# A change to a kernel

A Trainium2 kernel in raw Bass. Each change is traced through the code before it is run; then its result is given, and at the end why.

## The inputs

From the reference program:

~~~python
D_MODEL = 1024
BATCH = 1
SEQ = 1024
DEPTH = 2
DEC_BATCH = 8
DEC_SEQ = 1
PAST_LEN = 4096
PAGE_SIZE = 128
N_EVEN = (DEPTH + 1) // 2
N_ODD = DEPTH // 2
N_MOD = 6
EPS = 1e-6
NEG = -1e30
CONV_CH = D_MODEL // 2
CONV_W = 3
HG_WIDTH = D_MODEL // 2
HG_DK = 128
HG_HEADS = HG_WIDTH // HG_DK
HG_CHUNK = 64
EVEN_SPLITS = (CONV_CH, 2 * CONV_CH, 3 * CONV_CH, 3 * CONV_CH + HG_WIDTH,
               3 * CONV_CH + 2 * HG_WIDTH, 3 * CONV_CH + 3 * HG_WIDTH)
EVEN_IN = 3 * CONV_CH + 4 * HG_WIDTH
EVEN_OUT = CONV_CH + HG_WIDTH
MLA_HEADS = 8
NOPE = 128
ROPE_D = 64
V_D = 128
Q_LORA = 384
KV_LORA = 256
ROPE_THETA = 10000.0
MLA_SCALE = (NOPE + ROPE_D) ** -0.5
Q_BLOCK = 128
D_FF = ((8 * D_MODEL // 3 + 255) // 256) * 256
kernel_name = 'hybrid_conv_hgrn2_mla_adaln_decode_step'
F32 = jnp.float32
~~~

The reference program's inputs, by name, type and shape:

~~~text
x_prompt: float32 [1, 1024, 1024]
x_sample: float32 [8, 1, 1024]
c_prompt: float32 [1, 1024]
c_sample: float32 [8, 1024]
cache_conv: float32 [1, 8, 2, 512]
state_hgrn: float32 [1, 8, 4, 128, 128]
cache_ckv: float32 [1, 320, 128, 256]
cache_krope: float32 [1, 320, 128, 64]
page_table: int32 [8, 32]
w_ada: float32 [2, 1024, 6144]
b_ada: float32 [2, 6144]
norm_mix: float32 [2, 1024]
norm_ffn: float32 [2, 1024]
w_in_even: float32 [1, 1024, 3584]
conv_w: float32 [1, 3, 512]
hg_lb_logits: float32 [1, 512]
hg_gnorm: float32 [1, 128]
w_out_even: float32 [1, 1024, 1024]
w_dqkv: float32 [1, 1024, 704]
q_norm: float32 [1, 384]
w_uq: float32 [1, 384, 1536]
kv_norm: float32 [1, 256]
w_uk: float32 [1, 256, 8, 128]
w_uv: float32 [1, 256, 8, 128]
w_o: float32 [1, 1024, 1024]
w_gu: float32 [2, 1024, 5632]
w_down: float32 [2, 2816, 1024]
norm_final: float32 [1024]
~~~

## The kernel

This version passes the check below. Parts that the changes do not touch are left out, as marked.

~~~python
from contextlib import ExitStack
import concourse.bass as bass
import numpy as np
from concourse import mybir
F = mybir.dt.float32
R = mybir.dt.float32r
I32 = mybir.dt.int32
ACT = mybir.ActivationFunctionType
ALU = mybir.AluOpType
AX = mybir.AxisListType
RMAX = bass.bass_isa.ReduceOp.max
P = 128
D = 1024
KT = D // P
T = 1024
NS = 8
N = T + NS
# ... lines 18 to 20 left out
TB = T // P
EPS = 1e-6
CG = 4
GC = P // CG
NEG = -1e30
HEADS = 4
CH = 64
# ... lines 28 to 35 left out
ROPE = 64
HR = ROPE // 2
CT = 2
QT = 3
MLA_SCALE = (P + ROPE) ** -0.5
# ... lines 41 to 45 left out
PIECES = [(d, h * NBL // 2, NBL // 2) for d in range(4) for h in range(2)] + [(d, 0, NBL) for d in range(4, BL)]
AW = 256
ADA_SHIFT_SCALE = 2 * KT // 2
ADA_MIX = 3 * KT // 2
ADA_LAYER = 6 * KT // 2
EARLY_BANKS = (4, 5, 0, 1)
# ... lines 52 to 74 left out
HI_MIX, HI_OUT, HI_FFN0, HI_LAT, HI_CQ, HI_CKV, HI_FFN1 = (NC * n for n in (0, KT, 2 * KT, 3 * KT, 4 * KT, 4 * KT + QT, 4 * KT + QT + CT))
# ... lines 76 to 97 left out
def unit(u):
    d, small = divmod(u, 2)
    return (d % 2, d // 2, True) if small else (d % 2, TB - 1 - d // 2, False)
class InOrder:
# ... lines 102 to 114 left out
    def enter_from(self, i, per, first):
        self.start, self.per = self.base + self.n, per
        self.base, self.n = i * per + (self.start - first * per), 0
# ... lines 118 to 124 left out
def trunk(nc, x_prompt, x_sample, c_prompt, c_sample, cache_conv, state_hgrn, cache_ckv, cache_krope,
# ... lines 126 to 130 left out
    with ctx:
# ... lines 132 to 135 left out
        xT = sb("xT", [P, KT, N])
# ... lines 137 to 142 left out
        ident = sb("ident", [P, P])
# ... lines 144 to 150 left out
        siluc = sb("siluc", [P, KT, 1 + NS])
# ... lines 152 to 162 left out
        used = {}
        def lay(stage, name, shape, dt=F):
            at = used.get(stage, 0)
            used[stage] = at + int(np.prod(shape[1:])) * 4 + 31 & ~31
            assert used[stage] <= ARENA, (name, used[stage], ARENA)
            return nc.alloc_sbuf_tensor_at(name, shape, dt, offset=at0 + at)
        b_adaT = vec0[:, 0:96].rearrange("p (l i) -> p l i", l=2)
        gT = vec0[:, 96:128].rearrange("p (s l k) -> p s l k", s=2, l=2)
        finT = vec1[:, 0:8]
        convT = vec1[:, 8:20].rearrange("p (w j) -> p w j", w=3)
        gnT = vec1[:, 20:21]
        qnT = vec1[:, 21:24]
        kvnT = vec1[:, 24:26]
# ... lines 176 to 184 stand in the diff
        rows2 = lay("set", "rows2", [64, P])
        hf = lay("mix", "hf", [P, N])
        hk = lay("mix", "hk", [P, N])
        hq = lay("mix", "hq", [P, N])
        hv = lay("mix", "hv", [P, N])
        ug = lay("mix", "ug", [P, N + 2])
# ... lines 191 to 209 left out
        sil = [lay("ffn", f"sil{c}", [P, CW]) for c in range(NC)]
        NH = 6
        used["high"] = 4 * most * N * 2 - NH * CW * 4
        htmp = [lay("high", f"htmp{b}", [P, CW]) for b in range(NH)]
        atmp = [lay("ffn", f"atmp{c}", [P, CW]) for c in range(NC)]
        used["norm"] = used["ffn"]
# ... lines 216 to 221 stand in the diff
        acc_late = [lay("late", f"accl{c}", [P, CW]) for c in range(NC)]
        kr = lay("keep", "kr", [P, N])
        rc = lay("keep", "rc", [P, N])
        rsn = lay("keep", "rsn", [P, N])
        sw = [lay("keep", f"sw{c}", [P, CW]) for c in range(NC)]
        os32 = lay("keep", "os32", [P, MH, NS])
# ... lines 228 to 248 left out
        used["lat"] = used["pair"] = used["tail"] = used["keep"]
        qn = lay("lat", "qn", [P, 2, N])
        used["ckv"] = used["lat"]
        acc_ckv = [lay("ckv", f"acck{c}", [P, CW]) for c in range(NC)]
        qr = lay("lat", "qr", [P, N])
        used["pair"] = used["lat"]
        ckv32 = lay("lat", "ckv32", [P, CT, N])
        wukw = lay("lat", "wukw", [P, CT, MH * P])
        used["kv"] = used["lat"]
        used["lat"] = max(used["lat"], 4 * most * N * 2)
# ... lines 259 to 268 left out
        assert used["pair"] <= used["kv"]
        kn = lay("kv", "kn", [P, 2, N])
        vv = lay("kv", "vv", [P, TB, 2 * P])
        used["tok"] = used["kv"]
        quarter("kv", 3)
        assert used["kv"] <= used["late0"]
# ... lines 275 to 292 left out
        adae = [nc.alloc_sbuf_tensor_at(f"adae{i}", [P, KT, 2 * AW], F, offset=w_at - (2 - i // 2) * KT * N * 4 + i % 2 * 2 * KT * AW * 4)
                for i in range(ADA_SHIFT_SCALE // 2)]
        UQ = MH * (P + ROPE)
        wuqw = [free_h[:, 0:UQ], free_h[:, UQ:2 * UQ], free_l[:, 0:UQ]]
        used["own"] = 0
        wow = [lay("own", f"wow{w}", [P, MH, AW]) for w in range(2)]
        used["own"] = max(used["own"], used["keep"])
        wow += [lay("own", f"wow{w}", [P, MH, AW]) for w in range(2, 4)]
        assert used["own"] <= used["high"] - NH * CW * 4
        used["tail"] = used["kv"] - 2 * 5120 - 8192 - 8256
        wuvw = lay("tail", "wuvw", [P, CT, MH * P])
        own = lay("tail", "own", [P, D])
        ytok = [lay("fin", f"ytok{b}", [P, D]) for b in range(2)]
# ... lines 306 to 308 left out
        w34 = ctx.enter_context(nc.psum_tensor("bank34", [P, 1024], F))
        w56 = ctx.enter_context(nc.psum_tensor("bank56", [P, 1024], F))
        b7 = ctx.enter_context(nc.psum_tensor("bank7", [P, 512], F))
        bank = [t[:] for t in low] + [w[:, 512 * j:512 * j + 512] for w in (w34, w56) for j in range(2)] + [b7[:]]
        sbank = [w34, w56]
        vecs_loaded, ident_ready = map(sem, ("vecs_loaded", "ident_ready"))
        x_loaded = [sem(f"x_loaded{i}") for i in range(2)]
        ssq_ready, rtok_ready = map(sem, ("ssq_ready", "rtok_ready"))
        vec_bank, vec_ready, xt_bank, xt_dve = map(sem, ("vec_bank", "vec_ready", "xt_bank", "xt_dve"))
        ada_part = sem("ada_part")
        siluc_ready, ada_used, ada_copied, ada_back, ada_bank, mod_ready = map(
            sem, ("siluc_ready", "ada_used", "ada_copied", "ada_back", "ada_bank", "mod_ready"))
# ... lines 321 to 328 left out
        hi_ready, lo_ready = sem("hi_ready"), sem("lo_ready")
# ... lines 330 to 371 left out
        def _(sp):
            def load(g, b, dst, src):
                sp.wait_ge(w_split, g + 1)
                sp.sem_inc(turns, 1)
                sp.dma_start(dst, src).then_inc(w_loaded[b], 32)
            def load_ada(l, a, b):
                sp.wait_ge(ada_used, a + ADA_LAYER * l + 1)
# ... lines 379 to 392 stand in the diff
            def head_weights(s):
                load(G_IN + s, s % 2, wst[s % 2][:], win[:, :, Z_ORDER[s % 7], s // 7, :])
            def mixer():
                for h in range(HEADS):
                    for u in range(7):
                        if h > 0 or u > 1:
                            head_weights(7 * h + u)
                        if h == 0 and u == 3:
                            for a in range(ADA_SHIFT_SCALE + 2, ADA_MIX):
# ... lines 402 to 407 left out
            def out_proj():
# ... lines 409 to 411 left out
                for p, (k0, k1_) in enumerate(X_PARTS):
                    sp.wait_ge(lo_ready, HI_OUT + ROWS0 * (NC - 1) + k1_ if k1_ < KT else HI_FFN0)
                    sp.dma_start(xT[:, k0:k1_, :], x_rest[:, k0:k1_, :]).then_inc(x_back[p], 16)
# ... lines 415 to 449 left out
            def pair_weights(r, first, end):
# ... lines 451 to 455 left out
                for u in range(first, end):
# ... lines 457 to 459 left out
                    elif u == 2:
# ... lines 461 to 465 left out
                    elif u < 5:
                        load(g + u, b, wst[b][:, 0:CT, :], wk[:, :, bass.ds(r, 1), u - 3, :].rearrange("p k o m -> p k (o m)"))
                    elif u == 5:
# ... lines 469 to 482 left out
            def tokens_out(first, end):
                for i in range(first, end):
                    b = i % 4
                    rows = P if i < TB else NS
# ... lines 487 to 489 left out
                    sp.dma_start(dst_c, ctok[b][0:rows, 0:CT * P]).then_inc(tk_saved[b], 16)
                    sp.dma_start(dst_r, ctok[b][0:rows, CT * P:PW]).then_inc(tk_saved[b], 16)
# ... lines 492 to 521 left out
            def final():
                sp.wait_ge(conv_out, 1)
                for dst, r0, n in ((conv_prompt.rearrange("o b w (j p) -> (o b w j) p", p=P), 0, 8),
                                   (conv_sample.rearrange("o n w (j p) -> (o n w j) p", p=P), 8, 64)):
                    sp.dma_start(dst, crow[r0:r0 + n, :]).then_inc(saved, 16)
                for i in range(TB + 1):
                    b = i % 2
                    sp.wait_ge(yt_out[b], 2 * (i // 2) + 2)
                    dst = y_prompt[0, i * P:(i + 1) * P, :] if i < TB else y_sample.rearrange("n o d -> (n o) d")
                    sp.dma_start(dst, ytok[b][0:P if i < TB else NS, :]).then_inc(yt_saved[b], 16)
# ... lines 532 to 537 left out
            for b in range(2):
                sp.sem_inc(ada_loaded[b], 16 * ADA_SHIFT_SCALE // 2)
# ... lines 540 to 550 left out
        def _(pool):
# ... lines 552 to 576 left out
            def model_lows(hi0):
                for c in range(NC):
                    w = CW if c < NC - 1 else LASTP
                    for k in range(KT):
                        pool.wait_ge(hi_ready, hi0 + KT * c + k + 1)
# ... lines 582 to 612 left out
            def ffn(l, g0, hi0, after):
                model_lows(hi0)
                g = g0
                for f0, n in FFN_CHUNKS:
# ... lines 617 to 628 left out
                    if f0 + n == FT:
                        split_and_add(g, after)
# ... lines 631 to 699 left out
        def _(act):
            def high(dst, src, ready=hi_ready):
                nc.scalar.copy(dst, src).then_inc(ready, 1)
            def square(inst, k, c, src):
                if k == 0:
                    dst = acc_of[inst][c]
                else:
# ... lines 707 to 709 left out
                    dst = sq[j % 2]
                w = src.shape[-1]
                nc.scalar.activation(dst[:, 0:w], src, ACT.Square).then_inc(sq_ready, 1)
            def model_squares(inst, ready):
                for k in range(KT):
                    for c in range(NC):
                        ready(k, c)
                        square(inst, k, c, xT[:, k, cols(c)])
            def root(inst, c, scale):
                act.wait_ge(ss_ready, NC * inst + c + 1)
# ... lines 720 to 729 stand in the diff
                    nc.scalar.activation(h[:, 0:w], h[:, 0:w], ACT.Identity, bias=shift).then_inc(hi_ready, 1)
            def sample_highs(inst):
                act.wait_ge(us_ready, SAMPLE_NORM[inst] + 1)
                nc.scalar.copy(hh[:, :, T:N], us[:]).then_inc(ush_ready, 1)
            def model_norm(inst, ht0, which):
                root(inst, 0, 1.0 / D)
                late = inst == 5
                for c in range(NC):
                    if c + 1 < NC and not (late and c == 1):
                        root(inst, c + 1, 1.0 / D)
                    model_highs(ht0, which, c)
                    if late and c == 1:
                        root(inst, c + 1, 1.0 / D)
                sample_highs(inst)
            def ada_rows(a, b):
                act.wait_ge(ada_used, a + 1 + 2)
                act.wait_ge(ada_back, a + 1)
                nc.scalar.copy(adar[:], bank[4 + b][:, 0:AW]).then_inc(ada_copied, 1)
            def updated(g):
                return lambda k, c: act.wait_ge(bank_free[c], g + k + 2)
            def setup():
                for dst, src in ((rows1[26:34, :], c_prompt.rearrange("o (i p) -> (o i) p", p=P)),
                                 (rows1[34:98, :], c_sample.rearrange("n (i p) -> (n i) p", p=P)),
                                 (rows0[0:96, :], b_ada.rearrange("l (i p) -> (l i) p", p=P)),
                                 (rows0[96:112, :], norm_mix.rearrange("l (i p) -> (l i) p", p=P)),
                                 (rows0[112:128, :], norm_ffn.rearrange("l (i p) -> (l i) p", p=P)),
                                 (rows1[0:8, :], norm_final.rearrange("(i p) -> i p", p=P)),
                                 (rows1[8:20, :], conv_w.rearrange("o w (j p) -> (o w j) p", p=P)),
                                 (rows1[20:21, :], hg_gnorm),
                                 (rows1[21:24, :], q_norm.rearrange("o (i p) -> (o i) p", p=P)),
                                 (rows1[24:26, :], kv_norm.rearrange("o (i p) -> (o i) p", p=P)),
# ... lines 761 to 787 stand in the diff
                nc.scalar.activation(hk[:, cols(c)], bank[c][:, 0:CW], ACT.Sigmoid, scale=-1.0).then_inc(bank_free[c], 1)
            def split_high(g):
                b = g % 2
                act.wait_ge(w_loaded[b], 32 * (g // 2 + 1))
                act.wait_ge(bank_ready[NC - 1], g + 1)
                nc.scalar.copy(whi[b][:], wst[b][:]).then_inc(w_hi, 1)
            def head_norm(h):
                act.wait_ge(oacc_ready, h + 1)
                for c in range(NC):
                    nc.scalar.activation(hsq[c], oacc[:, cols(c)], ACT.Square).then_inc(hsq_ready, 1)
                def root_of(c, src):
                    nc.scalar.activation(hsq[c], src[:, 0:CW], ACT.Sqrt, bias=EPS, scale=1.0 / P).then_inc(hrt_ready, 1)
# ... lines 800 to 808 left out
            def mixer():
                for h in range(HEADS):
# ... lines 811 to 813 left out
                    def tokens(task, dst):
                        act.wait_ge(wk_ready, WK * h + task + 1)
                        nc.scalar.copy(dst, bank[5].rearrange("p (b k) -> p b k", b=4)).then_inc(wk_free, 1)
# ... lines 817 to 826 left out
                    if h == 0:
                        ada_rows(ADA_SHIFT_SCALE, 0)
                        ada_rows(ADA_SHIFT_SCALE + 1, 1)
                    for c in range(NC):
                        filled(SLOT_V, c)
                        nc.scalar.copy(hv[:, cols(c)], bank[c][:, 0:CW]).then_inc(bank_free[c], 1)
                        if h == 0 and c < 2:
                            ada_rows(ADA_SHIFT_SCALE + 2 + c, c)
# ... lines 835 to 846 left out
                    for c in range(NC):
                        filled(SLOT_G, c)
                        nc.scalar.activation(xT[:, h + HEADS, cols(c)], bank[c][:, 0:CW], ACT.Sigmoid).then_inc(gsig_ready, 1)
# ... lines 850 to 857 left out
            def first_rows(c):
# ... lines 859 to 861 left out
                for k in range(ROWS0):
                    high(hh[:, k, cols(c)], xT[:, k, cols(c)])
            def out_proj():
                head_norm(HEADS - 1)
                for c in range(NC):
                    act.wait_ge(y_ready, NC * (HEADS - 1) + c + 1)
                    high(hh[:, ROWS0, cols(c)], xT[:, ROWS0, cols(c)])
                ready = updated(G_OUT)
                for m in range(KT):
# ... lines 871 to 873 left out
                    for c in range(NC):
                        ready(m, c)
                        square(1, m, c, xT[:, m, cols(c)])
            def ffn(l, g0, inst, ht0):
                if l == 0:
                    act.wait_ge(mod_ready, 3)
                model_norm(inst, ht0, 2 * l + 1)
                g = g0
                for f0, n in FFN_CHUNKS:
                    act.wait_ge(bank_ready[NC - 1], g + READY0[NC - 1])
                    with_ada = l == 0 and f0 < ADA_LAYER // 2
                    with nc.scalar.Fori(0, n) as i:
                        m0 = i * 3 + 3 * (FT * l + f0)
                        for c in range(NC):
                            act.wait_ge(bank_ready[c], 2 * i + g + 1 + READY0[c])
                            act.wait_ge(act_ready, m0 + c + 1)
                            nc.scalar.activation(sil[c][:], bank[c][:, 0:CW], ACT.Silu).then_inc(bank_free[c], 1)
# ... lines 891 to 894 left out
                        for c in range(NC):
                            act.wait_ge(act_ready, m0 + c + 1 + NC)
                            high(one(ahi[:, bass.ds(i, 1), cols(c)]), atmp[c][:], ahi_ready)
                    g += 2 * n + KT
                model_squares(2 if l == 0 else 6, updated(g - KT))
            def swap_halves(dst, src, n, done):
# ... lines 901 to 903 left out
            def latents():
                act.wait_ge(mod_ready, 4)
# ... lines 906 to 924 left out
            def projections(r, between=lambda step: None):
                g = r * PAIR_SLOTS + G_PAIR
                def out_of(u, c, dst):
                    act.wait_ge(bank_ready[c], g + u + 1 + READY0[c])
                    nc.scalar.copy(dst, bank[c][:, 0:CW]).then_inc(bank_free[c], 1)
# ... lines 930 to 943 left out
            def attention(r):
# ... lines 945 to 954 left out
                def page_probs(d):
# ... lines 956 to 961 left out
                    nc.scalar.activation(pd[:, 0:w], bank[6][:, 0:w], ACT.Exp, bias=negm[:, d:d + 1], scale=MLA_SCALE,
                                         accum_out=part_sum[:, d:d + 1]).then_inc(dp_ready, 1)
                def probs(u):
# ... lines 965 to 968 left out
                    src = bank[1] if small else w34
                    nc.scalar.activation(pp[u % 2][:, 0:w], src[:, 0:w], ACT.Exp, bias=amx[u % 2][:, 1:2],
                                         scale=MLA_SCALE, accum_out=amx[u % 2][:, 2:3]).then_inc(p_ready, 1)
# ... lines 972 to 978 left out
                def output(u):
                    e, q, small = unit(u)
                    act.wait_ge(ao_ready, u0 + u + 1 + 2)
                    high(hh[:, O0 + e, q * P:(q + 1) * P], bank[0][:, 0:P], oh_ready)
# ... lines 983 to 1003 left out
            def pairs():
                def between(step):
                    if step[0] == "query":
                        e, c = step[1:]
                        if e == 0:
                            root(4, c, 1.0 / (CT * P))
                        else:
                            act.wait_ge(kr_ready, NC)
                            for k in range(CT):
                                act.wait_ge(ht_ready, 81 + CT * c + k + 1)
                                high(hh[:, QT + k, cols(c)], ckv32[:, k, cols(c)])
                    elif step[0] == "rotated":
                        act.wait_ge(kr_ready, NC)
                        nc.scalar.copy(kr[ROPE:P, :], kr[0:ROPE, :]).then_inc(kr2_ready, 1)
                        act.wait_ge(qs_ready, 1)
                        swap_halves(qsw[:], bank[6][0:ROPE, 0:MH * NS].rearrange("p (h n) -> p h n", h=MH), 2, qs_sw)
                    else:
                        e, c = step[1:]
                        tokens(3 * e + c)
                        if e == 1 and c == NC - 1:
                            for i in range(6, TB + 1):
                                tokens(i)
                def tokens(i):
                    b, rows = i % 4, P if i < TB else NS
                    act.wait_ge(tk_ready, i + 1)
                    act.wait_ge(tk_saved[b], 32 * (i // 4) + 32)
                    nc.scalar.copy(ctok[b][0:rows, :], bank[3 + i % 2][0:rows, 0:PW]).then_inc(tk_taken, 1)
                projections(0, between)
# ... lines 1032 to 1039 left out
                for w in range(4):
                    act.dma_start(wow[w][:], w_o[0].rearrange("(h p) (w m) -> p w h m", p=P, m=AW)[:, w]).then_inc(wow_loaded, 16)
                ready = updated(G_FFN1 - KT)
                for k in range(KT):
                    for c in range(NC):
                        ready(k, c)
                        square(5, k, c, xT[:, k, c * CW:c * CW + (CW if c < NC - 1 else LASTP)])
                    if k == 2:
                        weights_of(r)
            def final():
                for c in range(NC):
                    root(6, c, 1.0 / D)
                act.wait_ge(conv_bank, 1)
                nc.scalar.copy(crow[:], bank[0][0:72, 0:P]).then_inc(conv_out, 1)
                for i in range(TB + 1):
                    b, rows = i % 2, P if i < TB else NS
                    act.wait_ge(yt_bank[1], i + 1)
                    act.wait_ge(yt_saved[b], 16 * (i // 2) + 16)
                    nc.scalar.copy(ytok[b][0:rows, 512:D], bank[4 + 2 * b][0:rows, :]).then_inc(yt_out[b], 1)
# ... lines 1059 to 1072 left out
        def _(dve):
# ... lines 1074 to 1078 left out
            def column_roots(inst, c):
                rs_c = bank[SS_BANKS[inst][c]][:, 0:CW]
                if inst == 0:
                    dve.wait_ge(ss_ready, c + 1)
                    return rs_c
                dve.wait_ge(rt_ready, NC * inst + c + 1)
# ... lines 1085 to 1091 stand in the diff
                    rs_c = column_roots(inst, c)
                    w = CW if c < NC - 1 else LASTP
                    for k in range(KT):
                        m = KT * c + k
                        if m >= NH:
# ... lines 1097 to 1102 stand in the diff
                order(v.tensor_tensor(us[:], us[:], a[:, :, 1:1 + NS], ALU.mult))
                v.tensor_tensor(us[:], us[:], shift[:, :, 1:1 + NS], ALU.add).then_inc(us_ready, 1)
                dve.wait_ge(ush_ready, SAMPLE_NORM[inst] + 1)
                v.tensor_tensor(hl[:, :, T:N], us[:], hh[:, :, T:N].bitcast(F), ALU.subtract).then_inc(ls_ready, 1)
            def add_to_x(c, m, gate, src, turn, order=order):
                w = CW if c < NC - 1 else LASTP
                if c == NC - 1:
                    order(v.tensor_tensor(gtmp[:], src[:, w:CW], one(gate[:, bass.ds(m, 1), 1:1 + NS]), ALU.mult))
                xc = one(xT[:, bass.ds(m, 1), c * CW:c * CW + w])
                ins = v.scalar_tensor_tensor(xc, src[:, 0:w], one(gate[:, bass.ds(m, 1), 0:1]), xc, ALU.mult, ALU.add)
                if c == NC - 1:
                    order.put(ins)
                    xs = one(xT[:, bass.ds(m, 1), T:N])
# ... lines 1116 to 1120 left out
            def modulation(group, l, first, end, norms):
                dve.wait_ge(ada_bank, group + 1)
                order(v.tensor_tensor(mod[:, l, first:end], bank[6][:, first * 9:end * 9].rearrange("p (i n) -> p i n", n=9),
                                      b_adaT[:, l, first:end].unsqueeze(2).to_broadcast([P, end - first, 9]), ALU.add))
                for s in norms:
                    order(v.scalar_tensor_tensor(amp[:, 2 * l + s], mod[:, l, 24 * s + KT:24 * s + 2 * KT], 1.0,
# ... lines 1127 to 1155 stand in the diff
                for g in range(1, CG):
                    ins = v.tensor_tensor(sel[:], sel[:], ident[:, g * GC:g * GC + 1 + NS], ALU.add)
                    if g == CG - 1:
                        ins.then_inc(vec_ready, 1)
                    else:
                        order(ins)
            def vectors():
                for n, dst, src in ((0, vec0[:], bank[6][:, 0:P]), (1, vec1[:], bank[6][:, P:P + 98]),
                                    (2, cconv[:], bank[6][:, 256:320].rearrange("p (n w j) -> p n w j", n=NS, w=2))):
                    dve.wait_ge(vec_bank, n + 1)
                    v.tensor_copy(dst, src).then_inc(vec_ready, 1)
# ... lines 1167 to 1172 left out
            def blocks(t, first=0, n=NBL):
                return t[:, first * BL:(first + n) * BL].rearrange("p (b t) -> p b t", t=BL)
            def head_tail(h):
# ... lines 1176 to 1182 left out
                for c in range(NC):
                    dve.wait_ge(hrt_ready, NC * h + c + 1)
                    order(v.reciprocal(rs[:], hsq[c]))
                    dve.wait_ge(bank_free[c], G_IN + 7 * h + SLOT_G + 2)
                    order(v.scalar_tensor_tensor(oacc[:, cols(c)], oacc[:, cols(c)], gnT, rs[:], ALU.mult, ALU.mult))
                    y = xT[:, h + HEADS, cols(c)]
                    v.tensor_tensor(y, y, oacc[:, cols(c)], ALU.mult).then_inc(y_ready, 1)
            def head(h):
# ... lines 1191 to 1195 left out
                yc, yo = xT[:, h:h + 1, :], xT[:, h + HEADS:h + HEADS + 1, :]
# ... lines 1197 to 1224 left out
                def keys(b):
                    if b > 2:
                        dve.wait_ge(ki_used, 7 * h + b - 2)
                    if b > 1:
                        w = (b - 1) * BL
                        order.put(v.tensor_tensor(kiv[b % 2][:, :, 0:w], kiv[(b - 1) % 2][:, :, 0:w],
                                              fc[:, :, b - 1].unsqueeze(2).to_broadcast([P, NCH, w]), ALU.mult))
# ... lines 1232 to 1238 left out
                def product(n):
                    d, first, nb = PIECES[n]
                    if first == 0:
# ... lines 1242 to 1248 left out
                    v.tensor_tensor(ed[n % 2][:, 0:nb * w].rearrange("p (b t) -> p b t", t=w), blocks(mq, first, nb)[:, :, d:BL],
                                    blocks(hk, first, nb)[:, :, 0:w], ALU.mult).then_inc(e_ready, 1)
                def weigh(n):
                    d, first, nb = PIECES[n]
                    w = BL - d
                    src = bank[6 + n % 2][:, 0:nb * w].rearrange("p (b t) -> p b t", t=w)
                    o = blocks(oacc, first, nb)[:, :, d:BL]
                    val = blocks(hv, first, nb)[:, :, 0:w]
                    if d == 0:
                        v.tensor_tensor(o, src, val, ALU.mult).then_inc(bc_free[n % 2], 1)
                        dve.wait_ge(bc_free[n % 2], BC[n % 2] * h + n // 2 + 2)
                    else:
                        t = dtmp[:, 0:nb * w].rearrange("p (b t) -> p b t", t=w)
                        v.tensor_tensor(t, src, val, ALU.mult).then_inc(bc_free[n % 2], 1)
# ... lines 1263 to 1276 left out
                def states(n):
                    dve.wait_ge(wk_ready, WK * h + 4 + n + 1)
                    for q in range(4):
                        c = 4 * n + q
                        src = bank[5][:, q * P:(q + 1) * P]
# ... lines 1282 to 1327 left out
                v.tensor_tensor(dg, ident[:].unsqueeze(1).to_broadcast([P, NS, P]),
                                hv[:, T:N].unsqueeze(2).to_broadcast([P, NS, P]), ALU.mult).then_inc(dv_ready, 1)
# ... lines 1330 to 1332 left out
                for half in range(2):
                    rows = slice(CH * half, CH * half + CH)
                    v.tensor_copy(am[rows, :, CH * half + BL:CH * half + CH],
                                  w34[rows, 0:512].rearrange("p (c t) -> p c t", t=CH)[:, :, BL:CH]).then_inc(a_taken, 1)
                v.tensor_tensor(blocks(qb), blocks(qb), cp[:].unsqueeze(2).to_broadcast([P, NBL, BL]), ALU.mult).then_inc(qe_ready, 1)
# ... lines 1338 to 1412 left out
            def rope(dst, c, src, rows, done, turn):
                s = sw[c][0:rows, :]
                order(v.tensor_tensor(s, s, rsn[0:rows, cols(c)], ALU.mult))
                v.tensor_tensor(dst, src, rc[0:rows, cols(c)], ALU.mult).then_inc(bank_free[c], 1)
                dve.wait_ge(bank_free[c], turn + 1)
                v.tensor_tensor(dst, dst, s, ALU.add).then_inc(done, 1)
# ... lines 1419 to 1584 left out
            def shares(r):
# ... lines 1586 to 1588 left out
                v.tensor_tensor(selt[:], selw[:], total[:].unsqueeze(2).to_broadcast([P, 2, MH]), ALU.mult).then_inc(fill_out, 1)
            def contexts(r):
# ... lines 1591 to 1593 left out
                v.tensor_tensor(ctxs[:, bass.ds(2 * r, 2), :, :], ctx8[:, :, 0:CT, :],
                                rden[:].unsqueeze(2).to_broadcast([P, 2, CT, MH]), ALU.mult).then_inc(fill_out, 1)
# ... lines 1596 to 1656 left out
            def final():
                for c in range(NC):
                    rs_c = column_roots(6, c)
                    for k in range(KT):
                        x = xT[:, k, cols(c)]
                        v.scalar_tensor_tensor(x, x, finT[:, k:k + 1], rs_c, ALU.mult, ALU.mult).then_inc(f_ready, 1)
                for i in range(TB + 1):
                    b, rows = i % 2, P if i < TB else NS
                    dve.wait_ge(yt_bank[0], i + 1)
                    dve.wait_ge(yt_saved[b], 16 * (i // 2) + 16)
                    v.tensor_copy(ytok[b][0:rows, 0:512], bank[3 + 2 * b][0:rows, :]).then_inc(yt_out[b], 1)
# ... lines 1668 to 1681 left out
        def _(pe):
# ... lines 1683 to 1687 left out
            def part(g, b, c, nk, hi, lo, ready=None, ready_k=None, rows=P, w=CW):
# ... lines 1689 to 1693 left out
                for k in range(nk):
# ... lines 1695 to 1697 left out
                    last = three(bank[c][0:rows, 0:w], whi[b][:, k, 0:rows], wlo[b][:, k, 0:rows], hi[:, k, at],
                                 lo[:, k, at], k == 0, k == nk - 1)
                last.then_inc(bank_ready[c], 1)
            def slot(g, b, nk, hi, lo, ready=None, after=None, rows=P):
                for c in range(NC):
                    part(g, b, c, nk, hi, lo, ready, rows=rows)
                    if after:
                        after(c)
            def two_slots(g, nk, hi, lo, ready=None, ready_k=None, after=None, late_sums=None):
                for b, c in ((0, 0), (0, 1), (1, 0), (0, 2), (1, 1), (1, 2)):
# ... lines 1708 to 1714 left out
                    if after:
                        after(b, c)
            def sums(inst, first=0, end=NC):
                for c in range(first, end):
# ... lines 1719 to 1725 left out
            def lows_ready(hi0, nk):
                return lambda c: pe.wait_ge(lo_ready, hi0 + nk * (c + 1))
            def model_lows_ready(hi0, inst):
                def ready(c, k):
                    pe.wait_ge(lo_ready, hi0 + KT * c + k + 1)
# ... lines 1731 to 1733 left out
            def ada(a, i, b, l=0):
                pe.wait_ge(ada_loaded[b], 16 * i + 16 * (ADA_LAYER // 2) * l + 16)
                pe.wait_ge(ada_copied, a + ADA_LAYER * l + 1)
                for k in range(KT):
                    rows = slice(k % CG * GC, k % CG * GC + 1 + NS)
                    ins = mm(bank[4 + b][rows, 0:AW], siluc[:, k, :], adaw[b][:, k, :], start=k < CG, stop=k >= KT - CG)
# ... lines 1740 to 1743 left out
            def ada_turned(a, i, b, l=0):
                pe.wait_ge(ada_copied, a + ADA_LAYER * l + 1 + 2)
                pe.sem_inc(turns, 1)
                for q in range(AW // P):
                    ins = mm(bank[6][:, bass.ds(i * 36 + (2 * b + q) * 9, 9)], adar[:, q * P:(q + 1) * P], sel[:],
                             start=True, stop=True)
                ins.then_inc(ada_back, 1)
            def ada_done(n):
                pe.wait_ge(ada_back, n + 1)
# ... lines 1753 to 1790 stand in the diff
                mm(bank[SS_BANKS[0][c]][:, 0:CW], ones[:], drt[:].rearrange("p i t -> p (i t)")[:, cols(c)], start=True, stop=True
                   ).then_inc(ss_ready, 1)
            def early(a):
                if a % 2 == 0:
                    pe.wait_ge(page_in[a // 2], 16)
                if a >= 4:
                    pe.wait_ge(ada_copied, 2 + a - 4 + 1)
                for k in range(KT):
                    rows = slice(k % CG * GC, k % CG * GC + 1 + NS)
                    ins = mm(bank[EARLY_BANKS[a % 4]][rows, 0:AW], siluc[:, k, :], adae[a // 2][:, k, a % 2 * AW:(a % 2 + 1) * AW],
# ... lines 1801 to 1803 left out
            def early_turned(a):
                pe.wait_ge(ada_copied, 2 + a + 1)
                for q in range(AW // P):
# ... lines 1807 to 1832 left out
            def head(h):
# ... lines 1834 to 1846 left out
                def transposes(task, src):
# ... lines 1848 to 1853 left out
                    for q in range(4):
                        t = (4 * (task % 2) + q) * P
                        ins = nc.tensor.transpose(bank[5][:, q * P:(q + 1) * P], src[:, t:t + P], ident[:])
# ... lines 1857 to 1867 left out
                def outer(n):
                    pe.wait_ge(wk_free, WK * h + 4 + n + 1)
                    for q in (0, 2, 1, 3):
                        c = 4 * n + q
                        rows = slice(CH * (c % 2), CH * (c % 2) + CH)
# ... lines 1873 to 1875 left out
                        ins = mm(bank[5][:, q * P:(q + 1) * P], ktok[rows, c // 2, :], vtok[rows, c // 2, :], start=True, stop=True)
# ... lines 1877 to 1896 left out
                if h == 0:
# ... lines 1898 to 1902 left out
                    steps[SLOT_F, 0] = [lambda: column_roots(NC - 1)]
# ... lines 1904 to 1906 left out
                    steps[SLOT_CG, 0] = [lambda: pe.wait_ge(mod_ready, 2)] + steps[SLOT_CG, 0]
# ... lines 1908 to 1910 left out
                first = [(u, c) for u in range(2) for c in range(NC)]
                if h == 0:
                    first = [(0, 0), (0, 1), (1, 0), (0, 2), (1, 1), (1, 2)]
# ... lines 1914 to 1918 left out
            def out_proj():
# ... lines 1920 to 1934 left out
                with nc.tensor.Fori(1, KT // 2) as i:
                    for b in range(2):
                        j = 2 * i + (ADA_MIX - 4) // 2 + b
                        def after(c):
# ... lines 1939 to 2022 left out
            def ropes(r, d):
                for half in range(2):
                    pe.wait_ge(rope_in[2 * (d % 2) + half], 64 * (r * (STEPS // 2) + d // 2 + 1))
# ... lines 2026 to 2039 left out
            def page_scores(r, d, half):
                n = d // 4
                filled(r, "keys", d, 2 * half + 1)
                if half == 0:
# ... lines 2044 to 2046 left out
                    if d % 4 == 0:
                        for part_ in range(3):
                            for g in range(CG):
                                rows = slice(0, P) if part_ < CT else slice(g % 2 * ROPE, g % 2 * ROPE + ROPE)
                                mm(bank[6][g * GC:g * GC + MH, 2 * P:2 * P + NS], q2[rows, part_, n, :], ktn[rows, part_, :],
                                   start=part_ == 0, stop=part_ == CT)
                for part_ in range(3):
                    for g in range(CG):
                        rows = slice(0, P) if part_ < CT else slice(g % 2 * ROPE, g % 2 * ROPE + ROPE)
# ... lines 2056 to 2077 left out
            def peaks(r):
# ... lines 2079 to 2081 left out
                nc.tensor.transpose(bank[5][0:2, 0:P], last_m[:], ident[:]).then_inc(fill_ready, 1)
            def weights(r):
# ... lines 2084 to 2086 left out
                nc.tensor.transpose(bank[5][:, 0:2], wx, ident[0:2, 0:2]).then_inc(fill_ready, 1)
# ... lines 2088 to 2106 left out
            def attention(r):
# ... lines 2108 to 2110 left out
                def turned(u):
                    e, q, small = unit(u)
                    pe.wait_ge(pn_ready, u0 + u + 1)
                    for half, bk in ((0, 2), (1, 7)):
# ... lines 2115 to 2123 left out
                        ins.then_inc(pt_bank[half], 1)
# ... lines 2125 to 2194 left out
            def pairs():
                def tokens(i):
                    b = i % 2
                    ts, rows = (slice(i * P, (i + 1) * P), P) if i < TB else (slice(T, N), NS)
# ... lines 2199 to 2202 left out
                    nc.tensor.transpose(bank[3 + b][0:rows, CT * P:PW], kr[0:ROPE, ts], ident[0:ROPE, 0:ROPE]).then_inc(tk_ready, 1)
# ... lines 2204 to 2227 left out
                def between(step):
                    if step == 0:
                        sample_queries()
                        pe.wait_ge(ht_ready, 87)
                        pe.wait_ge(kr_ready, NC)
                        pe.wait_ge(lo_ready, HI_FFN1)
                        return
                    if step <= TB + 1:
                        tokens(step - 1)
                    if 5 <= step < 5 + MH:
                        latent_query(step - 5)
                    if 4 <= step < 4 + MH:
                        latent_weights(step - 4)
                    if step == 4 + MH:
                        pe.wait_ge(kr2_ready, 1)
                        pe.wait_ge(tk_taken, TB + 1)
                        first_scores(0)
# ... lines 2245 to 2253 left out
            def final():
# ... lines 2255 to 2257 left out
                nc.tensor.transpose(bank[0][0:72, 0:P], cout[:].rearrange("p s w j -> p (s w j)"), ident[:]).then_inc(conv_bank, 1)
                pe.wait_ge(f_ready, NC * KT)
                for i in range(TB + 1):
                    b = i % 2
                    ts, rows = (slice(i * P, (i + 1) * P), P) if i < TB else (slice(T, N), NS)
                    if i >= 2:
                        pe.wait_ge(yt_out[b], 2 * (i // 2))
                    for half in range(2):
                        for q in range(4):
                            ins = nc.tensor.transpose(bank[3 + 2 * b + half][0:rows, q * P:(q + 1) * P], xT[:, 4 * half + q, ts], ident[:])
                        ins.then_inc(yt_bank[half], 1)
            pe.sem_inc(ada_used, 2 + ADA_SHIFT_SCALE)
# ... lines 2270 to 2307 left out
~~~

## The check

Each version is built for the chip and then run in the instruction-level simulator with its race detector on. The run must end, and the outputs must be finite and agree with the reference within bounds. A version can fail by a data race, a semaphore race, a deadlock, NaN or inf, wrong values, a read of memory that it has not written, or a refusal by the build. The simulator fills memory that was never written with NaN and refuses most reads of bytes that still belong to an earlier tile. The race detector takes semaphore waits and drains, with what follows from them, as order. Queue order serves between TensorE's matmuls and transposes, except in the row-tile case below; on another engine it does not order a compute instruction's write after an earlier compute instruction's read, whatever the distance. It also counts as data races, when nothing orders them, two engines on one PSUM bank and 32-partition quadrant, reads included; two matmuls from different row tiles of one tiling mode into one bank and quadrant; and two Pool instructions in which different Q7 cores both read or both write the same 16 partitions, the cores being counted from each operand's start partition. A wait on an engine's compute instruction covers its earlier compute instructions. Most reads of SBUF or PSUM bytes last written under another tensor's name are refused, padding included.

## Change 1, to the kernel above

~~~diff
--- before.py
+++ after.py
@@ -176,9 +176,7 @@
         cT = vec1[:, 26:98].rearrange("p (n k) -> p n k", k=KT)
         xtok = lay("set", "xtok", [P, TB, D])
         xstok = lay("set", "xstok", [NS, D])
-        sqtok = lay("set", "sqtok", [P, D])
         adare = lay("set", "adare", [P, 4, AW])
-        rtok = lay("set", "rtok", [P, TB + 1])
         drt = lay("roots", "drt", [P, TB + 1, P])
         rows0 = lay("set", "rows0", [P, P])
         rows1 = lay("set", "rows1", [98, P])
@@ -216,6 +214,9 @@
         adaw = [lay("norm", f"adaw{b}", [P, KT, AW]) for b in range(2)]
         adar = lay("norm", "adar", [P, AW])
         us = lay("norm", "us", [P, KT, NS])
+        used["squares"] = used["high"]
+        sqtok = lay("squares", "sqtok", [P, D])
+        rtok = lay("squares", "rtok", [P, TB + 1])
         used["early"], used["late"] = used["high"], 70912
         used["late0"] = used["late"]
         acc_early = [lay("early", f"acce{c}", [P, CW]) for c in range(NC)]
@@ -379,14 +380,15 @@
                 sp.dma_start(adaw[b][:], w_ada[l].rearrange("(k p) (w m) -> p k w m", p=P, m=AW)[:, :, bass.ds(a, 1), :]
                              .rearrange("p k o m -> p k (o m)")).then_inc(ada_loaded[b], 16)
             def setup():
-                for i in range(TB):
-                    sp.dma_start(xtok[:, i, :], x_prompt[0, i * P:(i + 1) * P, :]).then_inc(x_loaded[i // 4], 16)
-                sp.dma_start(xstok[:], x_sample.rearrange("n o d -> (n o) d")).then_inc(x_loaded[1], 16)
                 for i in range(ADA_SHIFT_SCALE // 2):
                     sp.dma_start(adae[i][:], w_ada[0].rearrange("(k p) (w m) -> p k w m", p=P, m=2 * AW)[:, :, i, :]
                                  ).then_inc(page_in[i], 16)
-                    if i % 2 == 1:
-                        head_weights(i // 2)
+                for half in range(2):
+                    for i in range(4 * half, 4 * half + 4):
+                        sp.dma_start(xtok[:, i, :], x_prompt[0, i * P:(i + 1) * P, :]).then_inc(x_loaded[half], 16)
+                    if half == 1:
+                        sp.dma_start(xstok[:], x_sample.rearrange("n o d -> (n o) d")).then_inc(x_loaded[1], 16)
+                    head_weights(half)
                 for a in range(ADA_SHIFT_SCALE, ADA_SHIFT_SCALE + 2):
                     load_ada(0, a, a % 2)
             win = w_in_even[0].rearrange("(k p) (z j m) -> p k z j m", p=P, z=7, m=P)
@@ -720,10 +722,10 @@
                 if NC * inst + c > 0:
                     act.wait_ge(rs_ready, NC * inst + c)
                 nc.scalar.activation(rt[:], bank[SS_BANKS[inst][c]][:, 0:CW], ACT.Sqrt, bias=EPS, scale=scale).then_inc(rt_ready, 1)
-            def model_highs(ht0, which, c):
+            def model_highs(ht0, which, c, ks=range(KT)):
                 l, s = divmod(which, 2)
                 w = CW if c < NC - 1 else LASTP
-                for k in range(KT):
+                for k in ks:
                     act.wait_ge(ht_ready, ht0 + KT * c + k + 1)
                     h, shift = htmp[(KT * c + k) % NH], mod[:, l, 24 * s + k, 0:1]
                     nc.scalar.activation(hh[:, k, c * CW:c * CW + w], h[:, 0:w], ACT.Identity, bias=shift)
@@ -761,27 +763,30 @@
                                  (rows2[:], cache_conv.rearrange("o n w (j p) -> (o n w j) p", p=P))):
                     act.dma_start(dst, src).then_inc(vecs_loaded, 16)
                 act.wait_ge(rtok_ready, 1)
-                for i in range(TB + 1):
-                    rows = P if i < TB else NS
-                    src = xtok[:, i, :] if i < TB else xstok[:]
-                    if i % 4 == 0 and i < TB:
-                        act.wait_ge(x_loaded[i // 4], 64 + 16 * (i // 4))
-                    if i > 0:
-                        act.wait_ge(ssq_ready, i)
-                    nc.scalar.activation(sqtok[0:rows, :], src, ACT.Square, accum_out=rtok[0:rows, i:i + 1]).then_inc(ssq_ready, 1)
-                    if i == 3:
-                        act.wait_ge(vec_ready, 2)
-                        nc.scalar.activation(siluc[:].rearrange("p k n -> p n k"), cT, ACT.Silu).then_inc(siluc_ready, 1)
-                act.wait_ge(ssq_ready, TB + 1)
-                nc.scalar.activation(rtok[:], rtok[:], ACT.Sqrt, bias=EPS, scale=1.0 / D).then_inc(ssq_ready, 1)
+                act.wait_ge(vec_ready, 2)
+                nc.scalar.activation(siluc[:].rearrange("p k n -> p n k"), cT, ACT.Silu).then_inc(siluc_ready, 1)
+                token_squares(0)
                 act.wait_ge(mod_ready, 1)
-                model_highs(0, 0, 0)
+                model_highs(0, 0, 0, range(0, 4))
+                token_squares(1)
+                model_highs(0, 0, 0, range(4, KT))
                 model_highs(0, 0, 1)
                 act.wait_ge(ss_ready, NC)
                 forget(0, 0)
                 model_highs(0, 0, 2)
                 sample_highs(0)
                 act.dma_start(x_rest, xT[:]).then_inc(x_saved, 16)
+            def token_squares(half):
+                act.wait_ge(x_loaded[half], 64 + 16 * half)
+                first, end = (0, 4) if half == 0 else (4, TB + 1)
+                for i in range(first, end):
+                    rows = P if i < TB else NS
+                    src = xtok[:, i, :] if i < TB else xstok[:]
+                    if i > 0:
+                        act.wait_ge(ssq_ready, i + half)
+                    nc.scalar.activation(sqtok[0:rows, :], src, ACT.Square, accum_out=rtok[0:rows, i:i + 1]).then_inc(ssq_ready, 1)
+                act.wait_ge(ssq_ready, end + half)
+                nc.scalar.activation(rtok[:, first:end], rtok[:, first:end], ACT.Sqrt, bias=EPS, scale=1.0 / D).then_inc(ssq_ready, 1)
             def forget(h, c):
                 act.wait_ge(bank_ready[c], G_IN + 7 * h + SLOT_F + 1 + READY0[c])
                 nc.scalar.activation(hf[:, cols(c)], bank[c][:, 0:CW], ACT.Sigmoid)
@@ -1085,7 +1090,7 @@
                 v.reciprocal(rs_c, rt[:]).then_inc(rs_ready, 1)
                 dve.wait_ge(rs_ready, NC * inst + c + 1)
                 return rs_c
-            def model_norm(inst, ht0, hi0, which, after=None):
+            def model_norm(inst, ht0, hi0, which, after=None, between=None):
                 l, s = divmod(which, 2)
                 a, shift = amp[:, which], mod[:, l, 24 * s:24 * s + KT]
                 for c in range(NC):
@@ -1097,6 +1102,8 @@
                             dve.wait_ge(lo_ready, hi0 + m - NH + 1)
                         v.scalar_tensor_tensor(htmp[m % NH][:, 0:w], xT[:, k, c * CW:c * CW + w], a[:, k, 0:1], rs_c[:, 0:w],
                                                ALU.mult, ALU.mult).then_inc(ht_ready, 1)
+                        if between and c == 0:
+                            between(k)
                     if after and c in after:
                         after[c]()
                 order(v.tensor_tensor(us[:], xT[:, :, T:N], rs_c[:, LASTP:CW].unsqueeze(1).to_broadcast([P, KT, NS]), ALU.mult))
@@ -1127,29 +1134,35 @@
                                                  gT[:, s, l, :].unsqueeze(2).to_broadcast([P, KT, 9]), ALU.add, ALU.mult))
                 dve.sem_inc(mod_ready, 1)
             def setup():
+                for b in EARLY_BANKS:
+                    order(v.memset(bank[b][:, 0:AW], 0.0))
                 v.memset(rtok[:], 1.0).then_inc(rtok_ready, 1)
-                for n in range(2 * KT):
-                    half, k = divmod(n, KT)
-                    dve.wait_ge(xt_bank, n + 1)
-                    v.tensor_copy(xT[:, k, half * (T // 2):(half + 1) * (T // 2)], bank[n % 6]).then_inc(xt_dve, 1)
-                    if n == 1:
-                        vectors()
-                    elif n == KT:
-                        selection()
-                dve.wait_ge(xt_bank, 2 * KT + 1)
-                v.tensor_copy(xT[:, :, T:N], bank[7][:, 0:KT * NS].rearrange("p (k n) -> p k n", k=KT)).then_inc(xt_dve, 1)
+                vectors()
+                selection()
                 for a in range(ADA_SHIFT_SCALE):
-                    if a == 4:
-                        roots()
                     dve.wait_ge(ada_part, CG * a + CG)
                     v.tensor_copy(adare[:, a % 4, :], bank[EARLY_BANKS[a % 4]][:, 0:AW]).then_inc(ada_copied, 1)
                 modulation(0, 0, 0, 2 * KT, (0,))
-                model_norm(0, 0, HI_MIX, 0)
-            def roots():
-                dve.wait_ge(ssq_ready, TB + 2)
-                order(v.reciprocal(rtok[:], rtok[:]))
-                v.tensor_tensor(drt[:], ident[:].unsqueeze(1).to_broadcast([P, TB + 1, P]),
-                                rtok[:].unsqueeze(2).to_broadcast([P, TB + 1, P]), ALU.mult).then_inc(rtok_ready, 1)
+                for n in range(KT):
+                    input_out(n)
+                roots(0)
+                model_norm(0, 0, HI_MIX, 0, between=second_half)
+            def input_out(n):
+                half, k = divmod(n, KT)
+                dve.wait_ge(xt_bank, n + 1)
+                v.tensor_copy(xT[:, k, half * (T // 2):(half + 1) * (T // 2)], bank[n % 6]).then_inc(xt_dve, 1)
+            def second_half(k):
+                input_out(KT + k)
+                if k == KT - 1:
+                    dve.wait_ge(xt_bank, 2 * KT + 1)
+                    v.tensor_copy(xT[:, :, T:N], bank[6][:, 0:KT * NS].rearrange("p (k n) -> p k n", k=KT)).then_inc(xt_dve, 1)
+                    roots(1)
+            def roots(half):
+                first, end = (0, 4) if half == 0 else (4, TB + 1)
+                dve.wait_ge(ssq_ready, end + half + 1)
+                order(v.reciprocal(rtok[:, first:end], rtok[:, first:end]))
+                v.tensor_tensor(drt[:, first:end, :], ident[:].unsqueeze(1).to_broadcast([P, end - first, P]),
+                                rtok[:, first:end].unsqueeze(2).to_broadcast([P, end - first, P]), ALU.mult).then_inc(rtok_ready, 1)
             def selection():
                 dve.wait_ge(ident_ready, 2)
                 order(v.tensor_copy(sel[:], ident[:, 0:1 + NS]))
@@ -1753,38 +1766,42 @@
                 pe.sem_inc(ada_bank, 1)
             def setup():
                 pe.wait_ge(ident_ready, 2)
-                for half in range(2):
-                    pe.wait_ge(x_loaded[half], 64 + 16 * half)
-                    for k in range(KT):
-                        n = KT * half + k
-                        if n >= 6:
-                            pe.wait_ge(xt_dve, n - 6 + 1)
-                        for q in range(4):
-                            ins = nc.tensor.transpose(bank[n % 6][:, q * P:(q + 1) * P], xtok[:, 4 * half + q, k * P:(k + 1) * P], ident[:])
-                        ins.then_inc(xt_bank, 1)
-                        if n == 1:
-                            pe.wait_ge(vecs_loaded, 16 * 11)
-                            for dst, src, m in ((bank[6][:, 0:P], rows0, P), (bank[6][:, P:P + 98], rows1, 98),
-                                                (bank[6][:, 256:320], rows2, 64)):
-                                ins = nc.tensor.transpose(dst, src[:], ident[0:m, 0:m])
-                            ins.then_inc(vec_bank, 3)
-                for k in range(KT):
-                    ins = nc.tensor.transpose(bank[7][:, k * NS:(k + 1) * NS], xstok[:, k * P:(k + 1) * P], ident[0:NS, 0:NS])
-                ins.then_inc(xt_bank, 1)
+                pe.wait_ge(vecs_loaded, 16 * 11)
+                for dst, src, m in ((bank[6][:, 0:P], rows0, P), (bank[6][:, P:P + 98], rows1, 98),
+                                    (bank[6][:, 256:320], rows2, 64)):
+                    ins = nc.tensor.transpose(dst, src[:], ident[0:m, 0:m])
+                ins.then_inc(vec_bank, 3)
                 pe.wait_ge(siluc_ready, 1)
+                pe.wait_ge(rtok_ready, 1)
                 pe.wait_ge(vec_ready, 4)
-                pe.wait_ge(xt_dve, 2 * KT + 1)
                 for a in range(ADA_SHIFT_SCALE):
                     early(a)
                     if a > 1:
                         early_turned(a - 2)
-                    if a == ADA_SHIFT_SCALE - 2:
-                        pe.wait_ge(rtok_ready, 2)
-                        for c in range(2):
-                            column_roots(c)
                 for a in range(ADA_SHIFT_SCALE - 2, ADA_SHIFT_SCALE):
                     early_turned(a)
                 ada_done(ADA_SHIFT_SCALE)
+                input_turned(0)
+                pe.wait_ge(rtok_ready, 2)
+                column_roots(0)
+                input_turned(1)
+                pe.wait_ge(mod_ready, 1)
+                for k in range(KT):
+                    ins = nc.tensor.transpose(bank[6][:, k * NS:(k + 1) * NS], xstok[:, k * P:(k + 1) * P], ident[0:NS, 0:NS])
+                ins.then_inc(xt_bank, 1)
+                pe.wait_ge(xt_dve, 2 * KT + 1)
+                pe.wait_ge(rtok_ready, 3)
+                column_roots(1)
+            def input_turned(half):
+                pe.wait_ge(x_loaded[half], 64 + 16 * half)
+                for k in range(KT):
+                    n = KT * half + k
+                    if n >= 6:
+                        pe.wait_ge(xt_dve, n - 6 + 1)
+                    for q in range(4):
+                        ins = nc.tensor.transpose(bank[n % 6][:, q * P:(q + 1) * P],
+                                                  xtok[:, 4 * half + q, k * P:(k + 1) * P], ident[:])
+                    ins.then_inc(xt_bank, 1)
             def column_roots(c):
                 if c == NC - 1:
                     pe.wait_ge(ht_ready, SS_AFTER[0, c])
~~~

### Trace

**Step 1. Hunks in order.**
- Layout: `sqtok` and `rtok` leave "set" for a new stage "squares", based at `used["high"]`. `adare` and `rows0..2` move down.
- SP setup: the `adae` loads go first, then x half 0, `head_weights(0)`, x half 1 with `xstok`, `head_weights(1)`.
- `model_highs` gains `ks`.
- ACT setup: `siluc` comes first. `token_squares(0)` is followed by highs k 0..3, `token_squares(1)` and highs k 4..7. `ssq_ready` now ends at 11.
- DVE `model_norm` gains `between`.
- DVE setup: memsets of banks 4, 5, 0, 1, then vectors, selection, eight ada copies, modulation, eight x copies, `roots(0)`, and a norm interleaved with half 1.
- PE setup: vector transposes, ada, x half 0, `column_roots(0)`, x half 1, `xstok` into bank 6 (was 7), `column_roots(1)`.

**Step 2. Arena bytes.** With N=1032 and CW=344, "set" is now xtok 0..32768, xstok to 36864, adare to 40960, rows to 42496. `drt` is the first tile of "roots", so it starts at 0 with 4608 bytes, over xtok block 0 and 512 bytes of block 1. `htmp` starts at (most-1)*8256. Could `htmp` hit `xstok`, which is now live during column 0? `most` is not printed. However, "own" holds at least keep (3*4128 + 4128 + 256 = 16768) plus two `wow` of 8192, which is 33152, and `assert used["own"] <= used["high"] - NH * CW * 4` bounds it by (most-1)*8256. So most is at least 6 and `htmp` starts at 41280 or above. It can overlap only rows0/rows1, which PE reads before `vec_bank`.

**Step 3. The new home of `sqtok`/`rtok`.** They begin at 4*most*N*2 and take 4096+64 bytes. If "ffn" holds the two activation halves before it, `sil` starts there too; `sil` and `atmp` take 8256 bytes, so `adaw`, `adar` and `us` start beyond. `load_ada` into `adaw` during setup is then disjoint. `acc_early` shares the base and belongs to later square sums. Whether an unseen mix tile or Pool setup write reaches these bytes is in left-out lines.

**Step 4. `drt` over live xtok?** `roots(0)` writes bytes 0..2047 after `input_out(7)` waited `xt_bank` 8, so PE has finished blocks 0..3, and after `ssq_ready` 5, so ACT has squared them. `roots(1)` writes 2048..4607, still blocks 0 and 1. `column_roots(0)` reads drt columns 0..343, blocks 0..2, all written. `column_roots(1)` reads 344..687, blocks 2..5, after `rtok_ready` 3. Half 1's xtok begins at 16384 and is untouched.

**Step 5. `ssq_ready`.** Half 0: i=1 waits 1, i=3 waits 3, the root waits 4 and makes 5. DVE waits 4+0+1=5. Half 1: i=4 waits 5, i=8 waits 9, the root waits 10 and makes 11. DVE waits 9+1+1=11. Each wait also orders the next write of `sqtok` after the last. `rtok` columns 0..3 on DVE and 4..8 on ACT are disjoint. Rows 8..127 of column 8 keep the memset 1.0, for which ACT waits with `rtok_ready` 1.

**Step 6. Ada banks' unwritten partitions.** `early` writes rows g*32..g*32+8 only, while DVE copies all 128 partitions. Formerly x transposes had filled these banks. Is NaN read now? The four memsets cover `[:, 0:AW]` of exactly `EARLY_BANKS`, fp32, legal on DVE. PE waits `rtok_ready` 1, whose memset follows them on DVE. `start=k < CG` overwrites in each quadrant, so stale bits do not matter. `sel` multiplies the other rows, now zero.

**Step 7. Bank 6.** Vector transposes raise `vec_bank` by 3. DVE copies give `vec_ready` 3 and selection 4, and PE waits 4 before `early_turned` writes bank 6. `ada_done(8)` precedes `input_turned(0)`, so modulation can run. PE waits `mod_ready` 1, raised after ordered reads of bank 6, before the `xstok` transposes. Their reader is covered by `xt_dve` 17 before PE goes on. No same-bank overlap of engines appears.

**Step 8. Banks 0..5 for x.** n=0 writes bank 0, last copied by DVE as ada a=6. `early_turned(7)` waited `ada_copied` 2+7+1, so all eight copies are done. n=6 waits `xt_dve` 1, n=8 (bank 2) waits 3, n=15 (bank 3) waits 10.

**Step 9. `SS_BANKS[0][0]` must survive n=8..15.** DVE reads `rs_c` from that bank while PE fills 2,3,4,5,0,1,2,3. The tuple is not printed. The passing code wrote columns 0 and 1 while 5, 0, 1 and 6 were in ada use, leaving 2, 3, 4 or 7. Moving `xstok` from bank 7 to 6 fits bank 7 for column 0. If it were 2, 3 or 4, this would be a race; the printed lines do not fix it. Column 1's product is written after `xt_dve` 17, so bank 2 or 3 would be free there.

**Step 10. Cycle check.** PE needs `rtok_ready` 2; DVE gives it after eight copies and ACT's half 0, which follows ACT's waits for `rtok_ready` 1 and `vec_ready` 2 and itself waits for loads. DVE k=0 raises `ht_ready` 1, then `input_out(8)` waits `xt_bank` 9, whose PE wait is `xt_dve` 3. PE n=14 waits `xt_dve` 9, raised by `input_out(8)`. DVE k=6 waits `lo_ready` 1 and k=7 waits 2, from ACT highs 0 and 1, in the first group of four. `roots(1)` waits for ACT half 1, which needs `ht_ready` 4 and x loads. Only at column 1, m=10, is `lo_ready` 5 needed, after ACT reaches highs 4. No cycle.

**Step 11. DVE self-order.** The norm reads xT[:, k, 0:344] written by `input_out(k)`. `order(v.reciprocal(...))` in `roots(0)` stands between and covers earlier DVE work. Column 1 reads tokens 344..687, partly half 1; the ordered reciprocal in `roots(1)` follows all those copies and the sample copy. vec0 is read in modulation after selection's ordered operations.

**Step 12. Other overlaps.** `adae` is placed just below `w_at`, by its offsets two KT*N*4 regions, plausibly `hh` and `hl`. ACT writes `hh` only after `mod_ready` 1, when all early products are done. `forget(0, 0)` writes `hf` over `drt` after `ss_ready` 3. `x_loaded` counts 64 and 80 match 4 and 5 DMAs. SP's x half 1 follows `head_weights(0)`, whose `w_split` credit is in unseen lines; the earlier order also had it ahead of needed ada loads, so it cannot depend on the ada work that needs them; x work is not excluded that way.

**Step 13. Weighing.** Counts, order and lifetimes close on the printed lines. The riskiest access is DVE's read of column 0's root bank while PE refills banks 0..5, closed only by the inferred bank 7. Next is `htmp` written while `xstok` lives, closed by the "own" assertion. Unseen Pool setup remains a smaller risk. The forecast is a pass.

Verdict before the run: it passes the check (chance of passing: 79 in 100).

### Result

The version passed the check. It also gave the right result on a Trainium2 chip.

## Why change 1 passed

A near version failed with a data race:

~~~text
RaceCondition: Single-core race (core 0)
WRITE(rtok_53) without proper synchronization with prior op READ(htmp2_86) which is Pool instruction #17, but this WRITE is only synchronized with Pool instructions through #7.
Prior Instruction I-4871 :  PL TensorTensor wait:S[hi_ready]>=3 out=[dt.float32r@hl_set+2064:[[8256, 128], [1, 344]]] in=[dt.float32@htmp2_86_set:[[344, 128], [1, 344]], dt.float32@hh_set+2064:[[8256, 128], [1, 344]]] op=AluOpType.subtract  update:S[lo_ready]++1
[cut]
~~~

From that version to this one:

~~~diff
--- before.py
+++ after.py
@@ -177,7 +177,5 @@
         xtok = lay("set", "xtok", [P, TB, D])
         xstok = lay("set", "xstok", [NS, D])
-        sqtok = lay("set", "sqtok", [P, D])
         adare = lay("set", "adare", [P, 4, AW])
-        rtok = lay("set", "rtok", [P, TB + 1])
         drt = lay("roots", "drt", [P, TB + 1, P])
         rows0 = lay("set", "rows0", [P, P])
@@ -217,4 +215,7 @@
         adar = lay("norm", "adar", [P, AW])
         us = lay("norm", "us", [P, KT, NS])
+        used["squares"] = used["high"]
+        sqtok = lay("squares", "sqtok", [P, D])
+        rtok = lay("squares", "rtok", [P, TB + 1])
         used["early"], used["late"] = used["high"], 70912
         used["late0"] = used["late"]
~~~

The move is kept right by `used["squares"] = used["high"]`, taken after the `htmp` tiles are laid out. `token_squares(1)` and `roots(1)` now write `rtok` while column 0 of the norm already fills `htmp` and Pool reads it.

In the near version `rtok` lay in "set", after `xtok`, `xstok`, `sqtok` and `adare`: 32768 + 4096 + 4096 + 4096 = byte 45056, and its data take 36 bytes. The "own" assertion needs `most` of at least 6. With 6 (inferred), `htmp` begins at 41280 and `htmp2` covers 44032 to 45407, so `rtok` lies inside it.

The message agrees: a `WRITE(rtok_53)` against Pool's read of `htmp2_86`, the subtraction for k = 2 (`hl_set+2064`, `hi_ready` >= 3). The writer's engine is not named. It is likely ACT's `accum_out` in `token_squares(1)`, which follows highs 0 to 3 and waits for nothing from Pool.

In the passing version `sqtok` starts at `used["high"]`, 49536 with `most` = 6, where `htmp` ends, and `rtok` follows it at 53632. `xstok` ends at 36864, below 41280. The deciding rule comes from the message: a write needs a wait that covers another engine's earlier read of the same bytes.

The trace in hindsight. The forecast was right. Steps 2 and 3 decided it: `htmp` starts at 41280 or above, and `sqtok`/`rtok` start at its end. Step 3 did not say that the old place of `rtok` lay under `htmp`, and step 13 ranked another access as riskiest.

Step 2 is false in "It can overlap only rows0/rows1": `rows2` fills 41984 to 42495, inside `htmp0` (41280 to 42655). PE reads `rows2` before `vec_bank` too.

Step 9 guessed bank 7 from left-out `SS_BANKS`. Steps 3 and 12 rested on unseen layout, Pool setup and `w_split` lines. The pass settles in the checker that no race or deadlock arises there. It also leaves only bank 7 for column 0: n = 8 to 15 refill banks 0 to 5 and the `xstok` transposes write bank 6, with no wait for DVE's last read of column 0's roots.

To carry over. When a setup step is moved to overlap a later phase, add up in bytes where its scratch tiles lie against every tile that phase writes and another engine reads, here `rtok` against `htmp`.
